# A change to a kernel

A Trainium2 kernel in Tile for eight cores. Each change is traced through the code before it is run; then its result is given, and at the end why.

## The inputs

From the reference program:

~~~python
D_MODEL = 1024
BATCH = 1
SEQ = 1024
DEPTH = 2
CHUNK = 64
Q_BLOCK = 128
EPS = 1e-6
A_HEADS = D_MODEL // 128
A_HEAD_DIM = 64
A_V_DIM = 2 * A_HEAD_DIM
B_HEAD_DIM = 64
B_Q_HEADS = D_MODEL // B_HEAD_DIM
B_KV_HEADS = 4
B_GROUP = B_Q_HEADS // B_KV_HEADS
WINDOW = 128
WINDOW_CHUNKS = WINDOW // CHUNK
D_FF = 4 * D_MODEL
N_A = (DEPTH + 1) // 2
N_B = DEPTH - N_A
kernel_name = "yoco_diffattn_swa_sink_alibi_trunk"
_drawn_inputs = setup_float32
def setup_float32(seed: int = 0) -> dict:
    key = jax.random.key(0)
    ks = jax.random.split(key, 24)
    f32 = jnp.float32
    res_scale = (2.0 * DEPTH) ** -0.5
    def nrm(k, shape, scale):
        return jax.random.normal(k, shape, f32) * scale
    def gain(k, shape):
        return 1.0 + 0.05 * jax.random.normal(k, shape, f32)
    a_qkv_out = 2 * A_HEADS * 2 * A_HEAD_DIM + A_HEADS * A_V_DIM
    return {
        "x": jax.random.normal(ks[0], (BATCH, SEQ, D_MODEL), f32),
        "attn_norm_g": gain(ks[1], (DEPTH, D_MODEL)),
        "mlp_norm_g": gain(ks[2], (DEPTH, D_MODEL)),
        "a_w_qkv": nrm(ks[3], (N_A, D_MODEL, a_qkv_out), D_MODEL ** -0.5),
        "a_q_norm_g": gain(ks[4], (N_A, A_HEAD_DIM)),
        "a_k_norm_g": gain(ks[5], (N_A, A_HEAD_DIM)),
        "a_lambda_q1": nrm(ks[6], (N_A, A_HEAD_DIM), 0.1),
        "a_lambda_k1": nrm(ks[7], (N_A, A_HEAD_DIM), 0.1),
        "a_lambda_q2": nrm(ks[8], (N_A, A_HEAD_DIM), 0.1),
        "a_lambda_k2": nrm(ks[9], (N_A, A_HEAD_DIM), 0.1),
        "a_subln_g": gain(ks[10], (N_A, A_V_DIM)),
        "a_w_o": nrm(ks[11], (N_A, A_HEADS * A_V_DIM, D_MODEL), (A_HEADS * A_V_DIM) ** -0.5 * res_scale),
        "kv_norm_g": gain(ks[12], (D_MODEL,)),
        "w_kv": nrm(ks[13], (D_MODEL, 2 * B_KV_HEADS * B_HEAD_DIM), D_MODEL ** -0.5),
        "kv_k_norm_g": gain(ks[14], (B_HEAD_DIM,)),
        "b_w_q": nrm(ks[15], (N_B, D_MODEL, B_Q_HEADS * B_HEAD_DIM), D_MODEL ** -0.5),
        "b_q_norm_g": gain(ks[16], (N_B, B_HEAD_DIM)),
        "b_sinks": nrm(ks[17], (N_B, B_Q_HEADS), 1.0),
        "b_w_o": nrm(ks[18], (N_B, B_Q_HEADS * B_HEAD_DIM, D_MODEL), (B_Q_HEADS * B_HEAD_DIM) ** -0.5 * res_scale),
        "mlp_w_up": nrm(ks[19], (DEPTH, D_MODEL, D_FF), D_MODEL ** -0.5),
        "mlp_w_down": nrm(ks[20], (DEPTH, D_FF, D_MODEL), D_FF ** -0.5 * res_scale),
    }
def setup_float32(seed=0):
    import zlib
    import numpy as np
    out = dict(_drawn_inputs(seed))
    spreads = {}
    factors = {'a_q_norm_g': 3.183,
     'a_k_norm_g': 2.784,
     'a_lambda_q1': 5.37,
     'a_lambda_k2': 8.0,
     'kv_norm_g': 7.11,
     'kv_k_norm_g': 8.0,
     'b_q_norm_g': 8.0,
     'b_sinks': 8.0}
    for name, (base, spread) in spreads.items():
        noise = np.random.default_rng([zlib.crc32(name.encode()), seed]).standard_normal(out[name].shape)
        drawn = base * np.exp(spread * noise) if base else spread * noise
        out[name] = __import__('jax').numpy.asarray(drawn.astype(out[name].dtype))
    for name, factor in factors.items():
        out[name] = (out[name] * factor).astype(out[name].dtype)
    return out
def setup_inputs():
    return {k: jnp.asarray(v).astype(jnp.bfloat16) for k, v in setup_float32(0).items()}
~~~

## The kernel

This version passes the check below.

~~~python
import contextlib
import math
import numpy as np
import concourse.bass as bass
from concourse import mybir
from concourse.kernels.custom_comms.operand import DstId, remote_transfer
from concourse.libnrt import PhysicalAddress, get_dma_mask_from_physical, logical_to_physical_core_id
BF = mybir.dt.bfloat16
FH = mybir.dt.float16
F32 = mybir.dt.float32
AF = mybir.ActivationFunctionType
ALU = mybir.AluOpType
AX = mybir.AxisListType
G8 = [list(range(8))]
EPS = 1e-6
NEG = -1e30
NB = 9
def input_shard_spec():
    return {}
def kernel(tc, ins, outs):
    nc = tc.nc
    out = outs[0]
    es = contextlib.ExitStack()
    with es:
        cst = es.enter_context(tc.sbuf_pool(name="cst", bufs=1))
        wp = es.enter_context(tc.sbuf_pool(name="wp", bufs=NB))
        ps = es.enter_context(tc.psum_pool(name="ps", bufs=4))
        pbig = es.enter_context(tc.psum_pool(name="pbig", bufs=2))
        act = es.enter_context(tc.sbuf_pool(name="act", bufs=1))
        def sm(dt=F32):
            return ps.tile([128, 512 if dt == F32 else 1024], dt, name="sm")
        def big():
            return pbig.tile([128, 1024], F32, name="big")
        pid = nc.sync.partition_id()
        x = ins["x"]
        pt_cm = tc.sbuf_pool(name="ptA", bufs=2)
        pa_cm = tc.sbuf_pool(name="pa", bufs=1)
        pa = pa_cm.__enter__()
        nc.scalar.preload_act_table_set("natural_log_exp_and_others")
        xr = pa.tile([128, 8, 1024], BF, name="xr")
        wq3 = pa.tile([128, 8, 3, 128], BF, name="wq3")
        wsrc = ins["a_w_qkv"][0].rearrange("(k p) c -> p k c", p=128)
        def ldx(t):
            nc.sync.dma_start(out=xr[:, t, :], in_=x[0, t * 128:(t + 1) * 128, :])
        ident_np = np.eye(128, dtype=np.float32)
        dA = np.abs(np.arange(1024)[None, :] - 896 - np.arange(128)[:, None]).astype(np.float16)
        rr_ = np.arange(128) % 64
        dB = np.abs(64 + rr_[:, None] - np.arange(128)[None, :]).astype(np.float32)
        blk = np.zeros((128, 130), np.float32)
        blk[:64, :64] = 1
        blk[64:, 64:128] = 1
        blk[:64, 128] = 1
        blk[64:, 129] = 1
        cf = np.concatenate([ident_np, dB, blk], axis=1).astype(np.float32)
        t_cf = nc.inline_tensor(cf, name="t_cf")
        t_da = nc.inline_tensor(dA, name="t_da")
        pc = np.zeros((8, 128, 2), np.float32)
        for c in range(8):
            pc[c, :, 0] = 2.0 ** -(c + 1)
        pc[0, :64, 1] = 1e30
        t_pc = nc.inline_tensor(pc, name="t_pc")
        cfs = cst.tile([128, 386], F32, name="cfs")
        das = pa.tile([128, 1024], FH, name="das")
        pcs = cst.tile([128, 2], F32, name="pcs")
        graw = pa.tile([48, 128], BF, name="graw")
        ldx(0)
        nc.scalar.dma_start(out=cfs[:], in_=t_cf[:, :])
        ldx(1)
        dq = nc.scalar
        dq.dma_start(out=graw[0:16, :], in_=ins["attn_norm_g"].rearrange("l (t p) -> (l t) p", p=128))
        dq.dma_start(out=graw[16:32, :], in_=ins["mlp_norm_g"].rearrange("l (t p) -> (l t) p", p=128))
        dq.dma_start(out=graw[32:40, :], in_=ins["kv_norm_g"].rearrange("(t p) -> t p", p=128))
        for r, nm in enumerate(["a_q_norm_g", "a_k_norm_g", "b_q_norm_g"]):
            src = ins[nm][0:1, :]
            dq.dma_start(out=graw[40 + r:41 + r, :].rearrange("o (h d) -> o h d", h=2), in_=src.unsqueeze(1).to_broadcast((1, 2, 64)))
        dq.dma_start(out=graw[43:44, :].rearrange("o (h d) -> o h d", h=2),
                     in_=ins["kv_k_norm_g"].rearrange("(o d) -> o d", o=1).unsqueeze(1).to_broadcast((1, 2, 64)))
        dq.dma_start(out=graw[44:45, :], in_=ins["a_subln_g"][0:1, :])
        for j in range(2):
            nc.sync.dma_start(out=wq3[:, :, j, :], in_=wsrc[:, :, bass.ds(pid * 128 + j * 1024, 128)])
        ldx(2)
        ldx(3)
        nc.sync.dma_start(out=wq3[:, :, 2, :], in_=wsrc[:, :, bass.ds(pid * 128 + 2 * 1024, 128)])
        nc.sync.dma_start(out=pcs[:], in_=t_pc[bass.ds(pid, 1), :, :].rearrange("o p c -> p (o c)"))
        dq.dma_start(out=das[:], in_=t_da[:, :])
        for t in range(4, 8):
            ldx(t)
        xo = cst.tile([128, 1024], BF, name="xo")
        nc.sync.dma_start(out=xo[:], in_=x[0, bass.ds(pid * 128, 128), :])
        dq = nc.gpsimd
        lamr = cst.tile([128, 4, 64], BF, name="lamr")
        for j, nm in enumerate(["a_lambda_q1", "a_lambda_k1", "a_lambda_q2", "a_lambda_k2"]):
            dq.dma_start(out=lamr[:, j, :], in_=ins[nm][0:1, :].to_broadcast((128, 64)))
        sinkb = cst.tile([128, 16], BF, name="sinkb")
        dq.dma_start(out=sinkb[:], in_=ins["b_sinks"][0:1, :].to_broadcast((128, 16)))
        chunks = []
        wo_a = ins["a_w_o"][0].rearrange("(h p) c -> p h c", p=128)
        wo_b = ins["b_w_o"][0].rearrange("(h p) c -> p h c", p=128)
        wkv = ins["w_kv"].rearrange("(k p) c -> p k c", p=128)
        wqb = ins["b_w_q"][0].rearrange("(k p) c -> p k c", p=128)
        ups = [ins["mlp_w_up"][l].rearrange("(k p) c -> p k c", p=128) for l in range(2)]
        dns = [ins["mlp_w_down"][l].rearrange("(k p) c -> p k c", p=128) for l in range(2)]
        idx = {}
        def add(name, src, n):
            idx[name] = len(chunks)
            chunks.append((src, n))
        half = pid % 2
        for j in range(2):
            add(("woa", j), wo_a[:, 4 * j:4 * j + 4, :], (4, 1024))
        for l in range(2):
            for j in range(4):
                add(("up", l, j), ups[l][:, :, bass.ds(half * 2048 + 512 * j, 512)], (8, 512))
            for j in range(4):
                add(("dn", l, j), dns[l][:, bass.ds(half * 16 + 4 * j, 4), :], (4, 1024))
            if l == 0:
                add(("kv", 0), wkv[:, :, :], (8, 512))
                for j in range(2):
                    add(("q", j), wqb[:, :, 512 * j:512 * j + 512], (8, 512))
                for j in range(2):
                    add(("wob", j), wo_b[:, 4 * j:4 * j + 4, :], (4, 1024))
        loaded = {}
        nxt = [0]
        def prefetch(n=1):
            for _ in range(n):
                i = nxt[0]
                if i >= len(chunks):
                    return
                src, (a, b) = chunks[i]
                t = wp.tile([128, 4096], BF, name="w")
                v = t[:].rearrange("p (a b) -> p a b", a=a)
                nc.sync.dma_start(out=v[:, :a // 2, :], in_=src[:, :a // 2, :])
                nc.sync.dma_start(out=v[:, a // 2:, :], in_=src[:, a // 2:, :])
                loaded[i] = v
                nxt[0] += 1
        def W(name):
            return loaded[idx[name]]
        prefetch(NB)
        idb = cst.tile([128, 128], BF, name="idb")
        nc.vector.tensor_copy(idb[:], cfs[:, 0:128])
        idh = cst.tile([128, 128], FH, name="idh")
        nc.vector.tensor_copy(idh[:], cfs[:, 0:128])
        idf = cfs[:, 0:128]
        blkb = cst.tile([128, 130], BF, name="blkb")
        nc.vector.tensor_copy(blkb[:], cfs[:, 256:386])
        ones = cst.tile([128, 128], BF, name="ones")
        nc.vector.memset(ones[:], 1.0)
        epsm = cst.tile([128, 128], BF, name="epsm")
        nc.vector.memset(epsm[:], 64 * EPS / 1024)
        epst = cst.tile([128, 2], F32, name="epst")
        nc.vector.memset(epst[:, 0:1], EPS)
        nc.vector.memset(epst[:, 1:2], EPS * EPS)
        ep1, ep2 = epst[:, 0:1], epst[:, 1:2]
        pt = pt_cm.__enter__()
        xT = pa.tile([128, 8, 1024], BF, name="xT")
        ssx = pa.tile([128, 8], F32, name="ssx")
        rsx = pa.tile([128, 8], F32, name="rsx")
        Gd = pa.tile([128, 8, 128], BF, name="Gd")
        qh = pa.tile([128, 1024], FH, name="qh")
        kh = pa.tile([128, 1024], FH, name="kh")
        V = pa.tile([128, 8, 128], FH, name="V")
        osend = pa.tile([128, 8, 128], FH, name="osend")
        mx = pa.tile([128, 16], F32, name="mx")
        nmx = pa.tile([128, 16], F32, name="nmx")
        sme = pa.tile([128, 16], F32, name="sme")
        rs = pa.tile([128, 16], F32, name="rs")
        def rsqrt_row(dst, src, n, scale, bias):
            t = pt.tile([128, 512], F32, name="ln")
            nc.scalar.activation(t[:, :n], src, AF.Ln, bias=bias, scale=scale)
            nc.scalar.activation(dst, t[:, :n], AF.Exp, scale=-0.5)
        oT_ps = {}
        st_e, st_w, later = {}, {}, []
        GR = [(2, 4), (4, 8), (0, 2)]
        def att_S(i):
            n = (i + 1) * 128
            e = []
            both = big() if i < 4 else None
            for c in range(2):
                S = both[:, 512 * c:512 * c + 512] if i < 4 else big()
                for kb in range(0, n, 512):
                    w = min(512, n - kb)
                    nc.tensor.matmul(S[:, kb:kb + w], lhsT=qh[64 * c:64 * c + 64, i * 128:(i + 1) * 128],
                                     rhs=kh[64 * c:64 * c + 64, kb:kb + w], start=True, stop=True)
                L = pt.tile([128, 1024], F32, name="L")
                col = 2 * i + c
                nc.vector.tensor_tensor_reduce(L[:, :n], S[:, :n], TA[:, 896 - 128 * i:1024], 1.0, 3e38,
                                               ALU.add, ALU.min, mx[:, col:col + 1])
                E = pt.tile([128, 1024], FH, name="E%d" % c)
                nc.scalar.activation(E[:, :n], L[:, :n], AF.Exp, bias=mx[:, col:col + 1], scale=-1.0,
                                     accum_out=sme[:, col:col + 1])
                e.append(E)
            st_e[i] = e
        def att_B(i):
            e = st_e.pop(i)
            dg = pt.tile([128, 2, 128], FH, name="dg")
            nc.vector.reciprocal(rs[:, 2 * i:2 * i + 2], sme[:, 2 * i:2 * i + 2])
            nc.vector.tensor_scalar(dg[:, 0, :], idh[:], rs[:, 2 * i:2 * i + 1], None, ALU.mult)
            nc.vector.tensor_scalar(dg[:, 1, :], idh[:], rs[:, 2 * i + 1:2 * i + 2], nlam[:], ALU.mult, ALU.mult)
            wT = pt.tile([128, 8, 128], FH, name="wT")
            for j0 in range(0, i + 1, 4):
                p = sm()
                m = min(4, i + 1 - j0)
                for j in range(j0, j0 + m):
                    o_ = p[:, (j - j0) * 128:(j - j0 + 1) * 128]
                    nc.tensor.matmul(o_, lhsT=e[0][:, j * 128:(j + 1) * 128], rhs=dg[:, 0, :], start=True, stop=False)
                    nc.tensor.matmul(o_, lhsT=e[1][:, j * 128:(j + 1) * 128], rhs=dg[:, 1, :], start=False, stop=True)
                dst = wT[:, j0:j0 + m, :].rearrange("p a b -> p (a b)")
                if j0 == 0:
                    nc.scalar.copy(dst, p[:, :m * 128])
                else:
                    nc.vector.tensor_copy(dst, p[:, :m * 128])
            st_w[i] = wT
        def att_C(i):
            wT = st_w.pop(i)
            for gi, (a, b) in enumerate(GR):
                if a <= i < b:
                    break
            if gi not in oT_ps:
                oT_ps[gi] = (sm(), [])
            po, done = oT_ps[gi]
            done.append(i)
            o_ = po[:, (i - a) * 128:(i - a + 1) * 128]
            for j in range(i + 1):
                nc.tensor.matmul(o_, lhsT=V[:, j, :], rhs=wT[:, j, :], start=(j == 0), stop=(j == i))
            if len(done) == b - a:
                w = (b - a) * 128
                sq = pt.tile([128, 512], BF, name="sq")
                nc.scalar.activation(sq[:, :w], po[:, :w], AF.Square)
                def fin_o():
                    p2 = sm()
                    nc.tensor.matmul(p2[:, :w], lhsT=ones[:], rhs=sq[:, :w], start=True, stop=True)
                    rr = pt.tile([128, 512], F32, name="rr")
                    rsqrt_row(rr[:, :w], p2[:, :w], w, 1.0 / 128, ep1)
                    nc.vector.scalar_tensor_tensor(osend[:, a:b, :].rearrange("p a b -> p (a b)"), po[:, :w], gk[:, 2:3], rr[:, :w], ALU.mult, ALU.mult)
                later.append(fin_o)
        def flush():
            for f in later:
                f()
            del later[:]
        def ssq(t, eng):
            if eng == 0:
                junk = pt.tile([128, 1024], BF, name="junk")
                nc.scalar.activation(junk[:], xr[:, t, :], AF.Square, accum_out=ssx[:, t:t + 1])
            else:
                junk = pt.tile([128, 1024], BF, name="junk")
                nc.vector.tensor_tensor_reduce(junk[:], xr[:, t, :], xr[:, t, :], 1.0, 0.0, ALU.mult, ALU.add, ssx[:, t:t + 1])
            nc.gpsimd.tensor_scalar(Gd[:, t, :], idf, ssx[:, t:t + 1], 1.0, ALU.mult, ALU.mult)
        def xpair(t0, engs):
            p = pbig.tile([128, 2048], BF, name="big")
            for t in (t0, t0 + 1):
                h = (t - t0) * 1024
                for k in range(8):
                    nc.tensor.transpose(p[:, h + k * 128:h + (k + 1) * 128], xr[:, t, k * 128:(k + 1) * 128], idb[:])
                nc.vector.tensor_copy(xT[:, :, t * 128:(t + 1) * 128], p[:, h:h + 1024].rearrange("p (a b) -> p a b", a=8))
                ssq(t, engs[t - t0])
        def proj_mm(hf, nm):
            sl = slice(hf * 512, hf * 512 + 512)
            p = sm()
            for k in range(8):
                nc.tensor.matmul(p[:], lhsT=wqs[:, k, nm, :], rhs=xT[:, k, sl], start=(k == 0), stop=(k == 7))
            sq = pt.tile([128, 512], BF, name="sq")
            nc.scalar.activation(sq[:], p[:], AF.Square)
            return p, sq
        def proj_norm(hf, nm, p, sq):
            sl = slice(hf * 512, hf * 512 + 512)
            p2 = sm()
            nc.tensor.matmul(p2[:], lhsT=blkb[:, 0:128], rhs=sq[:], start=True, stop=False)
            nc.tensor.matmul(p2[:], lhsT=epsm[:], rhs=Gd[:, 4 * hf:4 * hf + 4, :].rearrange("p a b -> p (a b)"), start=False, stop=True)
            rr = pt.tile([128, 512], F32, name="rr")
            rsqrt_row(rr[:], p2[:], 512, 1.0 / 64, ep2)
            if nm == 0:
                nc.vector.tensor_tensor(qh[:, sl], p[:], rr[:], ALU.mult)
            else:
                nc.vector.scalar_tensor_tensor(kh[:, sl], p[:], gk[:, 0:1], rr[:], ALU.mult, ALU.mult)
        def proj_v(hf):
            rsqrt_row(rsx[:, 4 * hf:4 * hf + 4], ssx[:, 4 * hf:4 * hf + 4], 4, 1.0 / 1024, ep1)
            p = sm()
            for t in range(4):
                for k in range(8):
                    nc.tensor.matmul(p[:, t * 128:(t + 1) * 128], lhsT=xT[:, k, hf * 512 + t * 128:hf * 512 + (t + 1) * 128],
                                     rhs=wqs[:, k, 2, :], start=(k == 0), stop=(k == 7))
            nc.vector.tensor_tensor(V[:, 4 * hf:4 * hf + 4, :], p[:].rearrange("p (a b) -> p a b", a=4),
                                    rsx[:, 4 * hf:4 * hf + 4].unsqueeze(2).to_broadcast((128, 4, 128)), ALU.mult)
        xpair(0, (0, 0))
        pg = sm(BF)
        nc.tensor.transpose(pg[:, 0:45], graw[0:45, :], idb[0:45, 0:45])
        g = cst.tile([128, 48], F32, name="g")
        nc.vector.tensor_copy(g[:, 0:45], pg[:, 0:45])
        gA0, gA1, gM = g[:, 0:8], g[:, 8:16], [g[:, 16:24], g[:, 24:32]]
        gKV = g[:, 32:40]
        gk = cst.tile([128, 4], F32, name="gk")
        nc.vector.scalar_tensor_tensor(gk[:, 0:1], g[:, 40:41], -0.125, g[:, 41:42], ALU.mult, ALU.mult)
        nc.vector.scalar_tensor_tensor(gk[:, 1:2], g[:, 42:43], 0.125, g[:, 43:44], ALU.mult, ALU.mult)
        nc.vector.tensor_scalar(gk[:, 2:3], g[:, 44:45], 0.8, None, ALU.mult)
        TA = pa.tile([128, 1024], F32, name="TA")
        nc.vector.tensor_scalar(TA[:], das[:], pcs[:, 0:1], None, ALU.mult)
        nc.vector.memset(TA[0:64, 960:1024], -NEG)
        lt = cst.tile([128, 64], F32, name="lt")
        ls = cst.tile([128, 4], F32, name="ls")
        for j in range(2):
            nc.vector.tensor_tensor_reduce(lt[:], lamr[:, 2 * j, :], lamr[:, 2 * j + 1, :], 1.0, 0.0,
                                           ALU.mult, ALU.add, ls[:, j:j + 1])
        nc.scalar.activation(ls[:, 2:4], ls[:, 0:2], AF.Exp)
        nlam = cst.tile([128, 1], F32, name="nlam")
        nc.vector.scalar_tensor_tensor(nlam[:], ls[:, 3:4], -0.2, ls[:, 2:3], ALU.add, ALU.subtract)
        sink = cst.tile([128, 16], F32, name="sink")
        nc.vector.tensor_copy(sink[:], sinkb[:])
        wqs = pa.tile([128, 8, 3, 128], FH, name="wqs")
        for k in range(8):
            nc.vector.tensor_scalar(wqs[:, k, 0:2, :], wq3[:, k, 0:2, :], gA0[:, k:k + 1], None, ALU.mult)
        xpair(2, (0, 0))
        for k in range(8):
            nc.vector.tensor_scalar(wqs[:, k, 2, :], wq3[:, k, 2, :], gA0[:, k:k + 1], None, ALU.mult)
        q0 = proj_mm(0, 0)
        k0 = proj_mm(0, 1)
        xpair(4, (0, 1))
        proj_norm(0, 0, *q0)
        proj_norm(0, 1, *k0)
        xpair(6, (0, 1))
        proj_v(0)
        order = [3, 2, 7, 6, 5, 4, 1, 0]
        att_S(3)
        q1 = proj_mm(1, 0)
        k1 = proj_mm(1, 1)
        att_S(2)
        proj_norm(1, 0, *q1)
        att_B(3)
        proj_norm(1, 1, *k1)
        proj_v(1)
        for n in range(8):
            if n:
                att_B(order[n])
            flush()
            if n + 2 < 8:
                att_S(order[n + 2])
            att_C(order[n])
        flush()
        xoT = act.tile([128, 8, 128], BF, name="xoT")
        p = sm(BF)
        for k in range(8):
            nc.tensor.transpose(p[:, k * 128:(k + 1) * 128], xo[:, k * 128:(k + 1) * 128], idb[:])
        nc.vector.tensor_copy(xoT[:].rearrange("p a b -> p (a b)"), p[:])
        oall = act.tile([128, 8, 128], FH, name="oall")
        with tc.collective(replica_groups=G8, shared_outs=[oall[:]], sems=1) as cc:
            (r,) = cc.sems
            cc.remote_dma_broadcast_einops(oall[:], osend[:], remote_sem=r, rearrange="R p S f -> S p R f")
            cc.wait_inc(r, 16, acquire=[oall[:]])
        pt_cm.__exit__(None, None, None)
        pa_cm.__exit__(None, None, None)
        pt = es.enter_context(tc.sbuf_pool(name="ptB", bufs=2))
        mid = es.enter_context(tc.sbuf_pool(name="mid", bufs=1))
        hp = [mid.tile([128, 8, 128], FH, name="hp%d" % l) for l in range(2)]
        rp = [mid.tile([128, 128], F32, name="rp%d" % l) for l in range(2)]
        pr_ = [mid.tile([128, 1024], FH, name="pr%d" % l) for l in range(2)]
        khal = mid.tile([128, 4, 64], FH, name="khal")
        vw = [mid.tile([128, 256], FH, name="vw%d" % c) for c in range(2)]
        every = [mid.tile([128, 8, 256], BF, name="every%d" % n) for n in range(4)]
        cc = es.enter_context(tc.collective(
            replica_groups=G8, sems=12,
            shared_outs=[t[:] for t in hp + rp + pr_ + every] + [khal[:], vw[0][:]]))
        sem = iter(cc.sems)
        def pair_send(dst, src):
            r = next(sem)
            for arm in tc.SwitchCoreId([mybir.EngineType.Pool], n=128):
                me = arm.pa.phys
                to = me ^ 1
                pa_ = PhysicalAddress.from_phys(to)
                cc.remote_dma_fused([remote_transfer(
                    dst_ids=[DstId(rid=pa_.rid, pnc=pa_.pnc)], dma_engine_mask=get_dma_mask_from_physical(me, to),
                    remote_sem=r.sem, src=src, dst=dst)])
            cc.wait_inc(r, 16, acquire=[dst])
        def next_send(dst, src):
            r = next(sem)
            for arm in tc.SwitchCoreId([mybir.EngineType.Pool], n=256):
                lg = arm.logical % 128
                node = arm.node_id_4 & 1
                me = arm.pa.phys
                to = logical_to_physical_core_id(lg - lg % 8 + (lg + 1) % 8, node, trn_type="TRN2")
                pa_ = PhysicalAddress.from_phys(to)
                free = get_dma_mask_from_physical(me, to)
                m = sum(1 << e for e in [e for e in range(16) if free >> e & 1][:8])
                cc.remote_dma_fused([remote_transfer(
                    dst_ids=[DstId(rid=pa_.rid, pnc=pa_.pnc)], dma_engine_mask=m,
                    remote_sem=r.sem, src=src, dst=dst)])
            cc.wait_inc(r, 8, acquire=[dst])
        def fl(t):
            return t.rearrange("p a b -> p (a b)")
        def out_proj(rhs, names, res, dst):
            for q in range(2):
                p = sm()
                for j in range(4):
                    for h in range(8):
                        w = W(names[h // 4])
                        c = (4 * q + j) * 128
                        nc.tensor.matmul(p[:, j * 128:(j + 1) * 128], lhsT=w[:, h % 4, c:c + 128], rhs=rhs[:, h, :],
                                         start=(h == 0), stop=(h == 7))
                nc.vector.tensor_tensor(fl(dst[:, 4 * q:4 * q + 4, :]), p[:], fl(res[:, 4 * q:4 * q + 4, :]), ALU.add)
        def scaled(dst, src, gcol):
            for j in range(8):
                e = nc.gpsimd if j in (2, 5, 7) else nc.vector
                e.tensor_scalar(dst[:, j, :], src[:, j, :], gcol[:, j:j + 1], 1.0, ALU.mult, ALU.mult)
        def sumsq(src):
            sq = mid.tile([128, 8, 128], BF, name="sqx")
            for q in range(2):
                nc.scalar.activation(sq[:, 4 * q:4 * q + 4, :], src[:, 4 * q:4 * q + 4, :], AF.Square)
            return sq
        def rstd_bcast(sq, name):
            p = sm()
            for j in range(8):
                nc.tensor.matmul(p[:, 0:128], lhsT=ones[:], rhs=sq[:, j, :], start=(j == 0), stop=(j == 7))
            rr = mid.tile([128, 128], F32, name=name)
            rsqrt_row(rr[:], p[:, 0:128], 128, 1.0 / 1024, ep1)
            return rr
        def mlp_up(l, xin):
            h = mid.tile([128, 8, 128], FH, name="hT")
            scaled(h, xin, gM[l])
            pair_send(hp[l][:], h[:])
            rr = rstd_bcast(sumsq(xin), "rrm")
            pair_send(rp[l][:], rr[:])
            us = [mid.tile([128, 16, 128], FH, name="u%d" % s_) for s_ in range(2)]
            for j, s_ in ((0, 0), (1, 0), (0, 1), (1, 1), (2, 0), (2, 1), (3, 0), (3, 1)):
                hh, ri = ((h, rr), (hp[l], rp[l]))[s_]
                w = W(("up", l, j))
                p = sm()
                for f in range(4):
                    for k in range(8):
                        nc.tensor.matmul(p[:, f * 128:(f + 1) * 128], lhsT=w[:, k, f * 128:(f + 1) * 128], rhs=hh[:, k, :],
                                         start=(k == 0), stop=(k == 7))
                if s_:
                    prefetch()
                rl = pt.tile([128, 4, 128], FH, name="rl")
                nc.vector.scalar_tensor_tensor(rl[:], p[:].rearrange("p (a b) -> p a b", a=4), 0.0,
                                               ri[:].unsqueeze(1).to_broadcast((128, 4, 128)), ALU.max, ALU.mult)
                nc.scalar.activation(us[s_][:, 4 * j:4 * j + 4, :], rl[:], AF.Square)
            return us
        x1 = mid.tile([128, 8, 128], F32, name="x1")
        out_proj(oall, [("woa", 0), ("woa", 1)], xoT, x1)
        us = mlp_up(0, x1)
        ps_ = mid.tile([128, 1024], FH, name="ps_")
        tsum = mid.tile([128, 1024], F32, name="tsum")
        def down_T(u, last):
            pd = big()
            for j in range(4):
                w = W(("dn", 0, j))
                for c, kk in ([(c, kk) for kk in range(4) for c in range(8)] if j < 3 else
                              [(c, kk) for c in range(8) for kk in range(4)]):
                    st = j == 0 and kk == 0
                    nc.tensor.matmul(pd[:, c * 128:(c + 1) * 128], lhsT=w[:, kk, c * 128:(c + 1) * 128], rhs=u[:, 4 * j + kk, :],
                                     start=st and c % 4 == 0, stop=(j == 3 and kk == 3), skip_group_check=True)
                if last:
                    prefetch()
            return pd
        pd = down_T(us[1], False)
        nc.vector.tensor_copy(ps_[:, 0:512], pd[:, 0:512])
        nc.scalar.copy(ps_[:, 512:1024], pd[:, 512:1024])
        pair_send(pr_[0][:], ps_[:])
        pd = down_T(us[0], True)
        nc.vector.tensor_tensor(tsum[:], fl(x1[:]), pr_[0][:], ALU.add)
        x2 = mid.tile([128, 8, 128], F32, name="x2")
        for q in range(2):
            nc.vector.tensor_tensor(fl(x2[:, 4 * q:4 * q + 4, :]), pd[:, 512 * q:512 * q + 512], tsum[:, 512 * q:512 * q + 512], ALU.add)
        mid_b = tc.sbuf_pool(name="midb", bufs=1)
        mb = mid_b.__enter__()
        Bt = mb.tile([128, 16, 128], F32, name="Bt")
        dBm = mb.tile([128, 128], F32, name="dBm")
        nc.vector.tensor_copy(dBm[:], cfs[:, 128:256])
        nc.vector.tensor_scalar(dBm[:, 0:64], dBm[:, 0:64], pcs[:, 1:2], None, ALU.add)
        for h in range(16):
            nc.vector.tensor_scalar(Bt[:, h, :], dBm[:], -float(2.0 ** (-0.5 * (h + 1))), None, ALU.mult)
        hkv = mb.tile([128, 8, 128], FH, name="hkv")
        scaled(hkv, x2, gKV)
        sq2 = sumsq(x2)
        hq = mb.tile([128, 8, 128], FH, name="hq")
        scaled(hq, x2, gA1)
        rr2 = rstd_bcast(sq2, "rr2")
        pc1 = sm()
        for j in range(8):
            nc.tensor.matmul(pc1[:, 0:1], lhsT=sq2[:, j, :], rhs=ones[:, 0:1], start=(j == 0), stop=(j == 7))
        rc2 = mid.tile([128, 1], F32, name="rc2")
        rsqrt_row(rc2[:], pc1[:, 0:1], 1, 1.0 / 1024, ep1)
        wk = W(("kv", 0))
        pk = sm()
        for gh in range(4):
            for k in range(8):
                for d in range(2):
                    nc.tensor.matmul(pk[64 * d:64 * d + 64, gh * 128:(gh + 1) * 128], lhsT=wk[:, k, gh * 64:gh * 64 + 64],
                                     rhs=hkv[:, k, :], start=(k == 0), stop=(k == 7), skip_group_check=True)
        kb = mb.tile([128, 512], F32, name="kb")
        bc4 = rr2[:].unsqueeze(1).to_broadcast((128, 4, 128))
        nc.vector.tensor_tensor(kb[:].rearrange("p (a b) -> p a b", a=4), pk[:].rearrange("p (a b) -> p a b", a=4), bc4, ALU.mult)
        sqk = pt.tile([128, 512], BF, name="sq")
        nc.scalar.activation(sqk[:], kb[:], AF.Square)
        p2 = sm()
        nc.tensor.matmul(p2[:], lhsT=blkb[:, 0:128], rhs=sqk[:], start=True, stop=True)
        rrk = pt.tile([128, 512], F32, name="rr")
        rsqrt_row(rrk[:], p2[:], 512, 1.0 / 64, ep1)
        kwin = mb.tile([128, 4, 128], FH, name="kwin")
        nc.vector.scalar_tensor_tensor(kwin[:], kb[:].rearrange("p (a b) -> p a b", a=4), gk[:, 1:2],
                                       rrk[:].rearrange("p (a b) -> p a b", a=4), ALU.mult, ALU.mult)
        pv = sm()
        for k in range(8):
            nc.tensor.matmul(pv[:, 0:256], lhsT=hkv[:, k, :], rhs=wk[:, k, 256:512], start=(k == 0), stop=(k == 7))
        nc.vector.tensor_scalar(vw[1][:], pv[:, 0:256], rc2[:], None, ALU.mult)
        nc.vector.tensor_copy(vw[0][64:128, :], vw[1][0:64, :])
        next_send(vw[0][0:64, :], vw[1][64:128, :])
        khs = mb.tile([128, 4, 64], FH, name="khs")
        nc.vector.tensor_copy(khs[:], kwin[:, :, 64:128])
        next_send(khal[:], khs[:])
        prefetch()
        qb = mb.tile([128, 8, 128], FH, name="qb")
        sqq = mb.tile([128, 8, 128], BF, name="sqq")
        for q in range(2):
            w = W(("q", q))
            p = sm()
            for f in range(4):
                for k in range(8):
                    nc.tensor.matmul(p[:, f * 128:(f + 1) * 128], lhsT=w[:, k, f * 128:(f + 1) * 128], rhs=hq[:, k, :],
                                     start=(k == 0), stop=(k == 7))
            nc.vector.tensor_tensor(qb[:, 4 * q:4 * q + 4, :], p[:].rearrange("p (a b) -> p a b", a=4), bc4, ALU.mult)
            nc.scalar.activation(sqq[:, 4 * q:4 * q + 4, :], qb[:, 4 * q:4 * q + 4, :], AF.Square)
        prefetch(2)
        pr = sm()
        for j in range(8):
            nc.tensor.matmul(pr[:, 2 * j:2 * j + 2], lhsT=sqq[:, j, :], rhs=blkb[:, 128:130], start=True, stop=True)
        rq = mid.tile([128, 16], F32, name="rq")
        rsqrt_row(rq[:], pr[:, 0:16], 16, 1.0 / 64, ep1)
        mB = mid.tile([128, 16], F32, name="mB")
        nmB = mid.tile([128, 16], F32, name="nmB")
        sB = mid.tile([128, 16], F32, name="sB")
        sk = mid.tile([128, 16], F32, name="sk")
        oB = mid.tile([128, 8, 128], FH, name="oB")
        Ens = {}
        def swa_S(gh):
            S = big()
            for c, lo, hi in ((1, 0, 128), (0, 64, 128), (0, 0, 64)):
                for j in range(4):
                    h = 4 * gh + j
                    par, tq = h % 2, h // 2
                    o = 512 * par + 128 * (j // 2)
                    pp_ = slice(64 * par, 64 * par + 64)
                    if c == 1:
                        rhs = kwin[pp_, gh, :]
                    else:
                        rhs = kwin[pp_, gh, 0:64] if lo else khal[pp_, gh, :]
                    nc.tensor.matmul(S[64 * c:64 * c + 64, o + lo:o + hi], lhsT=qb[pp_, tq, 64 * c:64 * c + 64],
                                     rhs=rhs, start=True, stop=True)
            L = pt.tile([128, 512], F32, name="L0")
            for j in range(4):
                h = 4 * gh + j
                o = 512 * (h % 2) + 128 * (j // 2)
                nc.vector.scalar_tensor_tensor(L[:, 128 * j:128 * j + 128], S[:, o:o + 128], rq[:, h:h + 1], Bt[:, h, :], ALU.mult, ALU.add)
            hs = slice(4 * gh, 4 * gh + 4)
            nc.vector.tensor_reduce(mB[:, hs], L[:, 0:512].rearrange("p (a b) -> p a b", a=4), AX.X, ALU.max)
            nc.vector.tensor_tensor(mB[:, hs], mB[:, hs], sink[:, hs], ALU.max)
            nc.vector.tensor_scalar(nmB[:, hs], mB[:, hs], -1.0, None, ALU.mult)
            E = pt.tile([128, 512], FH, name="En2")
            for j in range(4):
                h = 4 * gh + j
                nc.scalar.activation(E[:, 128 * j:128 * j + 128], L[:, 128 * j:128 * j + 128], AF.Exp, bias=nmB[:, h:h + 1],
                                     accum_out=sB[:, h:h + 1])
            nc.vector.tensor_tensor(sk[:, hs], sink[:, hs], mB[:, hs], ALU.subtract)
            nc.scalar.activation(sk[:, hs], sk[:, hs], AF.Exp)
            nc.vector.tensor_tensor(sB[:, hs], sB[:, hs], sk[:, hs], ALU.add)
            nc.vector.reciprocal(sB[:, hs], sB[:, hs])
            En = pt.tile([128, 512], FH, name="En")
            for j in range(4):
                h = 4 * gh + j
                nc.vector.tensor_scalar(En[:, 128 * j:128 * j + 128], E[:, 128 * j:128 * j + 128], sB[:, h:h + 1], None, ALU.mult)
            Ens[gh] = En
        def swa_PV(gh):
            En = Ens.pop(gh)
            pp = sm(FH)
            for j in range(4):
                nc.tensor.transpose(pp[:, 128 * j:128 * j + 128], En[:, 128 * j:128 * j + 128], idh[:])
            PT = pt.tile([128, 4, 128], FH, name="PT")
            nc.vector.tensor_copy(fl(PT[:]), pp[:, 0:512])
            po = sm()
            for j in range(4):
                par = j % 2
                for c in range(2):
                    nc.tensor.matmul(po[64 * par:64 * par + 64, 128 * (j // 2) + 64 * c:128 * (j // 2) + 64 * c + 64],
                                     lhsT=vw[c][:, 64 * gh:64 * gh + 64], rhs=PT[:, j, 64 * c:64 * c + 64], start=True, stop=True)
            nc.scalar.copy(fl(oB[:, 2 * gh:2 * gh + 2, :]), po[:, 0:256])
        swa_S(0)
        for gh in range(4):
            if gh < 3:
                swa_S(gh + 1)
            swa_PV(gh)
        x3 = mid.tile([128, 8, 128], F32, name="x3")
        out_proj(oB, [("wob", 0), ("wob", 1)], x2, x3)
        prefetch(2)
        us = mlp_up(1, x3)
        x3r = mid.tile([128, 1024], F32, name="x3r")
        p = big()
        for j in range(8):
            nc.tensor.transpose(p[:, j * 128:(j + 1) * 128], x3[:, j, :], idf)
        for q in range(2):
            nc.scalar.copy(x3r[:, 512 * q:512 * q + 512], p[:, 512 * q:512 * q + 512])
        def down_rows(p, u, lo, n):
            for kt in range(16):
                nc.tensor.matmul(p, lhsT=u[:, kt, :], rhs=W(("dn", 1, kt // 4))[:, kt % 4, lo:lo + n], start=(kt == 0), stop=(kt == 15))
        for n in range(2):
            p = sm()
            down_rows(p[:], us[1], 512 * n, 512)
            if n == 0:
                nc.vector.tensor_copy(ps_[:, 0:512], p[:])
            else:
                nc.scalar.copy(ps_[:, 512:1024], p[:])
        pair_send(pr_[1][:], ps_[:])
        nc.vector.tensor_tensor(x3r[:], x3r[:], pr_[1][:], ALU.add)
        fin = mid.tile([128, 4, 256], BF, name="fin")
        for n in range(4):
            p = sm()
            down_rows(p[:, 0:256], us[0], 256 * n, 256)
            nc.vector.tensor_tensor(fin[:, n, :], p[:, 0:256], x3r[:, 256 * n:256 * n + 256], ALU.add)
            r = next(sem)
            cc.remote_dma_broadcast_einops(every[n][:], fin[:, n, :], remote_sem=r, repeat="R p f -> S p R f")
            cc.wait_inc(r, 16, acquire=[every[n][:]])
            nc.scalar.dma_start(out=out[0].rearrange("(r p) d -> p r d", p=128)[:, :, 256 * n:256 * n + 256], in_=every[n][:])
        mid_b.__exit__(None, None, None)
~~~

## The check

Each version is built for the chip and then run in the instruction-level simulator with its race detector on. The run must end, and the outputs must be finite and agree with the reference within bounds. A version can fail by a data race, a semaphore race, a deadlock, NaN or inf, wrong values, a read of memory that it has not written, or a refusal by the build. The simulator fills memory that was never written with NaN and refuses most reads of bytes that still belong to an earlier tile. Tile gives a tile its slot at its first write; tiles of one tag take their slots in the order in which the code first writes them, while other ready work may be reordered; a deadlock over slots is found when the kernel is built. The race detector takes semaphore waits and drains, with what follows from them, as order. Queue order serves between TensorE's matmuls and transposes, except in the row-tile case below; on another engine it does not order a compute instruction's write after an earlier compute instruction's read, whatever the distance. It also counts as data races, when nothing orders them, two engines on one PSUM bank and 32-partition quadrant, reads included; two matmuls from different row tiles of one tiling mode into one bank and quadrant; and two Pool instructions in which different Q7 cores both read or both write the same 16 partitions, the cores being counted from each operand's start partition. A wait on an engine's compute instruction covers its earlier compute instructions. Most reads of SBUF or PSUM bytes last written under another tensor's name are refused, padding included.

## Change 1, to the kernel above

~~~diff
--- before.py
+++ after.py
@@ -289,7 +289,7 @@
         gKV = g[:, 32:40]
         gk = cst.tile([128, 4], F32, name="gk")
         nc.vector.scalar_tensor_tensor(gk[:, 0:1], g[:, 40:41], -0.125, g[:, 41:42], ALU.mult, ALU.mult)
-        nc.vector.scalar_tensor_tensor(gk[:, 1:2], g[:, 42:43], 0.125, g[:, 43:44], ALU.mult, ALU.mult)
+        nc.vector.scalar_tensor_tensor(gk[:, 1:2], g[:, 42:43], -0.125, g[:, 43:44], ALU.mult, ALU.mult)
         nc.vector.tensor_scalar(gk[:, 2:3], g[:, 44:45], 0.8, None, ALU.mult)
         TA = pa.tile([128, 1024], F32, name="TA")
         nc.vector.tensor_scalar(TA[:], das[:], pcs[:, 0:1], None, ALU.mult)
@@ -382,6 +382,20 @@
                     dst_ids=[DstId(rid=pa_.rid, pnc=pa_.pnc)], dma_engine_mask=m,
                     remote_sem=r.sem, src=src, dst=dst)])
             cc.wait_inc(r, 8, acquire=[dst])
+        def gather(dst, src):
+            r = next(sem)
+            for arm in tc.SwitchCoreId([mybir.EngineType.Pool], n=256):
+                lg = arm.logical % 128
+                me = arm.pa.phys
+                to = logical_to_physical_core_id(lg - lg % 8, arm.node_id_4 & 1, trn_type="TRN2")
+                pa_ = PhysicalAddress.from_phys(to)
+                free = get_dma_mask_from_physical(me, to)
+                m = sum(1 << e for e in [e for e in range(16) if free >> e & 1][:8])
+                cc.remote_dma_fused([remote_transfer(
+                    dst_ids=[DstId(rid=pa_.rid, pnc=pa_.pnc)], dma_engine_mask=m,
+                    remote_sem=r.sem, src=src, dst=dst[:, lg % 8, :])])
+                if lg % 8 == 0:
+                    cc.wait_inc(r, 64, acquire=[dst[:]])
         def fl(t):
             return t.rearrange("p a b -> p (a b)")
         def out_proj(rhs, names, res, dst):
@@ -391,7 +405,7 @@
                     for h in range(8):
                         w = W(names[h // 4])
                         c = (4 * q + j) * 128
-                        nc.tensor.matmul(p[:, j * 128:(j + 1) * 128], lhsT=w[:, h % 4, c:c + 128], rhs=rhs[:, h, :],
+                        nc.tensor.matmul(p[:, j * 128:(j + 1) * 128], lhsT=w[:, h % 4, c:c + 128], rhs=rhs(h),
                                          start=(h == 0), stop=(h == 7))
                 nc.vector.tensor_tensor(fl(dst[:, 4 * q:4 * q + 4, :]), p[:], fl(res[:, 4 * q:4 * q + 4, :]), ALU.add)
         def scaled(dst, src, gcol):
@@ -433,50 +447,48 @@
                 nc.scalar.activation(us[s_][:, 4 * j:4 * j + 4, :], rl[:], AF.Square)
             return us
         x1 = mid.tile([128, 8, 128], F32, name="x1")
-        out_proj(oall, [("woa", 0), ("woa", 1)], xoT, x1)
+        out_proj(lambda h: oall[:, h, :], [("woa", 0), ("woa", 1)], xoT, x1)
         us = mlp_up(0, x1)
         ps_ = mid.tile([128, 1024], FH, name="ps_")
         tsum = mid.tile([128, 1024], F32, name="tsum")
         def down_T(u, last):
-            pd = big()
+            pd = [sm(), sm()]
             for j in range(4):
                 w = W(("dn", 0, j))
                 for c, kk in ([(c, kk) for kk in range(4) for c in range(8)] if j < 3 else
                               [(c, kk) for c in range(8) for kk in range(4)]):
                     st = j == 0 and kk == 0
-                    nc.tensor.matmul(pd[:, c * 128:(c + 1) * 128], lhsT=w[:, kk, c * 128:(c + 1) * 128], rhs=u[:, 4 * j + kk, :],
+                    nc.tensor.matmul(pd[c // 4][:, c % 4 * 128:(c % 4 + 1) * 128], lhsT=w[:, kk, c * 128:(c + 1) * 128], rhs=u[:, 4 * j + kk, :],
                                      start=st and c % 4 == 0, stop=(j == 3 and kk == 3), skip_group_check=True)
                 if last:
                     prefetch()
             return pd
         pd = down_T(us[1], False)
-        nc.vector.tensor_copy(ps_[:, 0:512], pd[:, 0:512])
-        nc.scalar.copy(ps_[:, 512:1024], pd[:, 512:1024])
+        nc.vector.tensor_copy(ps_[:, 0:512], pd[0][:])
+        nc.scalar.copy(ps_[:, 512:1024], pd[1][:])
         pair_send(pr_[0][:], ps_[:])
         pd = down_T(us[0], True)
         nc.vector.tensor_tensor(tsum[:], fl(x1[:]), pr_[0][:], ALU.add)
         x2 = mid.tile([128, 8, 128], F32, name="x2")
         for q in range(2):
-            nc.vector.tensor_tensor(fl(x2[:, 4 * q:4 * q + 4, :]), pd[:, 512 * q:512 * q + 512], tsum[:, 512 * q:512 * q + 512], ALU.add)
+            nc.vector.tensor_tensor(fl(x2[:, 4 * q:4 * q + 4, :]), pd[q][:], tsum[:, 512 * q:512 * q + 512], ALU.add)
         mid_b = tc.sbuf_pool(name="midb", bufs=1)
         mb = mid_b.__enter__()
         Bt = mb.tile([128, 16, 128], F32, name="Bt")
         dBm = mb.tile([128, 128], F32, name="dBm")
         nc.vector.tensor_copy(dBm[:], cfs[:, 128:256])
-        nc.vector.tensor_scalar(dBm[:, 0:64], dBm[:, 0:64], pcs[:, 1:2], None, ALU.add)
         for h in range(16):
-            nc.vector.tensor_scalar(Bt[:, h, :], dBm[:], -float(2.0 ** (-0.5 * (h + 1))), None, ALU.mult)
+            nc.vector.tensor_scalar(Bt[:, h, :], dBm[:], float(2.0 ** (-0.5 * (h + 1))), None, ALU.mult)
+            nc.vector.tensor_scalar(Bt[0:64, h, 0:64], Bt[0:64, h, 0:64], pcs[0:64, 1:2], None, ALU.add)
+        nsink = mid.tile([128, 16], F32, name="nsink")
+        nc.vector.tensor_scalar(nsink[:], sink[:], -1.0, None, ALU.mult)
+        def v4(t):
+            return t.rearrange("p (a b) -> p a b", a=4)
         hkv = mb.tile([128, 8, 128], FH, name="hkv")
         scaled(hkv, x2, gKV)
         sq2 = sumsq(x2)
         hq = mb.tile([128, 8, 128], FH, name="hq")
         scaled(hq, x2, gA1)
-        rr2 = rstd_bcast(sq2, "rr2")
-        pc1 = sm()
-        for j in range(8):
-            nc.tensor.matmul(pc1[:, 0:1], lhsT=sq2[:, j, :], rhs=ones[:, 0:1], start=(j == 0), stop=(j == 7))
-        rc2 = mid.tile([128, 1], F32, name="rc2")
-        rsqrt_row(rc2[:], pc1[:, 0:1], 1, 1.0 / 1024, ep1)
         wk = W(("kv", 0))
         pk = sm()
         for gh in range(4):
@@ -484,50 +496,59 @@
                 for d in range(2):
                     nc.tensor.matmul(pk[64 * d:64 * d + 64, gh * 128:(gh + 1) * 128], lhsT=wk[:, k, gh * 64:gh * 64 + 64],
                                      rhs=hkv[:, k, :], start=(k == 0), stop=(k == 7), skip_group_check=True)
+        rr2 = rstd_bcast(sq2, "rr2")
+        pc1 = sm()
+        for j in range(8):
+            nc.tensor.matmul(pc1[:, 0:1], lhsT=sq2[:, j, :], rhs=ones[:, 0:1], start=(j == 0), stop=(j == 7))
+        rc2 = mid.tile([128, 1], F32, name="rc2")
+        rsqrt_row(rc2[:], pc1[:, 0:1], 1, 1.0 / 1024, ep1)
         kb = mb.tile([128, 512], F32, name="kb")
         bc4 = rr2[:].unsqueeze(1).to_broadcast((128, 4, 128))
-        nc.vector.tensor_tensor(kb[:].rearrange("p (a b) -> p a b", a=4), pk[:].rearrange("p (a b) -> p a b", a=4), bc4, ALU.mult)
+        nc.vector.tensor_tensor(v4(kb[:]), v4(pk[:]), bc4, ALU.mult)
         sqk = pt.tile([128, 512], BF, name="sq")
         nc.scalar.activation(sqk[:], kb[:], AF.Square)
-        p2 = sm()
-        nc.tensor.matmul(p2[:], lhsT=blkb[:, 0:128], rhs=sqk[:], start=True, stop=True)
-        rrk = pt.tile([128, 512], F32, name="rr")
-        rsqrt_row(rrk[:], p2[:], 512, 1.0 / 64, ep1)
-        kwin = mb.tile([128, 4, 128], FH, name="kwin")
-        nc.vector.scalar_tensor_tensor(kwin[:], kb[:].rearrange("p (a b) -> p a b", a=4), gk[:, 1:2],
-                                       rrk[:].rearrange("p (a b) -> p a b", a=4), ALU.mult, ALU.mult)
         pv = sm()
         for k in range(8):
             nc.tensor.matmul(pv[:, 0:256], lhsT=hkv[:, k, :], rhs=wk[:, k, 256:512], start=(k == 0), stop=(k == 7))
         nc.vector.tensor_scalar(vw[1][:], pv[:, 0:256], rc2[:], None, ALU.mult)
         nc.vector.tensor_copy(vw[0][64:128, :], vw[1][0:64, :])
         next_send(vw[0][0:64, :], vw[1][64:128, :])
+        qf = [mb.tile([128, 512], F32, name="qf%d" % q) for q in range(2)]
+        qb = [mb.tile([128, 4, 128], FH, name="qb%d" % q) for q in range(2)]
+        kwin = mb.tile([128, 4, 128], FH, name="kwin")
         khs = mb.tile([128, 4, 64], FH, name="khs")
-        nc.vector.tensor_copy(khs[:], kwin[:, :, 64:128])
-        next_send(khal[:], khs[:])
-        prefetch()
-        qb = mb.tile([128, 8, 128], FH, name="qb")
-        sqq = mb.tile([128, 8, 128], BF, name="sqq")
-        for q in range(2):
+        def q_mm(q):
             w = W(("q", q))
             p = sm()
             for f in range(4):
                 for k in range(8):
                     nc.tensor.matmul(p[:, f * 128:(f + 1) * 128], lhsT=w[:, k, f * 128:(f + 1) * 128], rhs=hq[:, k, :],
                                      start=(k == 0), stop=(k == 7))
-            nc.vector.tensor_tensor(qb[:, 4 * q:4 * q + 4, :], p[:].rearrange("p (a b) -> p a b", a=4), bc4, ALU.mult)
-            nc.scalar.activation(sqq[:, 4 * q:4 * q + 4, :], qb[:, 4 * q:4 * q + 4, :], AF.Square)
-        prefetch(2)
-        pr = sm()
-        for j in range(8):
-            nc.tensor.matmul(pr[:, 2 * j:2 * j + 2], lhsT=sqq[:, j, :], rhs=blkb[:, 128:130], start=True, stop=True)
-        rq = mid.tile([128, 16], F32, name="rq")
-        rsqrt_row(rq[:], pr[:, 0:16], 16, 1.0 / 64, ep1)
+            nc.vector.tensor_tensor(v4(qf[q][:]), v4(p[:]), bc4, ALU.mult)
+            sq = pt.tile([128, 512], BF, name="sq")
+            nc.scalar.activation(sq[:], qf[q][:], AF.Square)
+            return sq
+        def head_norm(dst, src, sq, gain):
+            p2 = sm()
+            nc.tensor.matmul(p2[:], lhsT=blkb[:, 0:128], rhs=sq[:], start=True, stop=True)
+            r_ = pt.tile([128, 512], F32, name="rr")
+            rsqrt_row(r_[:], p2[:], 512, 1.0 / 64, ep1)
+            if gain is None:
+                nc.vector.tensor_tensor(fl(dst), src, r_[:], ALU.mult)
+            else:
+                nc.vector.scalar_tensor_tensor(fl(dst), src, gain, r_[:], ALU.mult, ALU.mult)
+        s0 = q_mm(0)
+        head_norm(kwin[:], kb[:], sqk, gk[:, 1:2])
+        nc.vector.tensor_copy(khs[:], kwin[:, :, 64:128])
+        next_send(khal[:], khs[:])
+        s1 = q_mm(1)
+        head_norm(qb[0][:], qf[0][:], s0, None)
+        head_norm(qb[1][:], qf[1][:], s1, None)
+        prefetch(3)
         mB = mid.tile([128, 16], F32, name="mB")
-        nmB = mid.tile([128, 16], F32, name="nmB")
         sB = mid.tile([128, 16], F32, name="sB")
         sk = mid.tile([128, 16], F32, name="sk")
-        oB = mid.tile([128, 8, 128], FH, name="oB")
+        oB = [mid.tile([128, 4, 128], FH, name="oB%d" % q) for q in range(2)]
         Ens = {}
         def swa_S(gh):
             S = big()
@@ -541,30 +562,30 @@
                         rhs = kwin[pp_, gh, :]
                     else:
                         rhs = kwin[pp_, gh, 0:64] if lo else khal[pp_, gh, :]
-                    nc.tensor.matmul(S[64 * c:64 * c + 64, o + lo:o + hi], lhsT=qb[pp_, tq, 64 * c:64 * c + 64],
+                    nc.tensor.matmul(S[64 * c:64 * c + 64, o + lo:o + hi], lhsT=qb[tq // 4][pp_, tq % 4, 64 * c:64 * c + 64],
                                      rhs=rhs, start=True, stop=True)
             L = pt.tile([128, 512], F32, name="L0")
             for j in range(4):
                 h = 4 * gh + j
                 o = 512 * (h % 2) + 128 * (j // 2)
-                nc.vector.scalar_tensor_tensor(L[:, 128 * j:128 * j + 128], S[:, o:o + 128], rq[:, h:h + 1], Bt[:, h, :], ALU.mult, ALU.add)
+                nc.vector.tensor_tensor_reduce(L[:, 128 * j:128 * j + 128], S[:, o:o + 128], Bt[:, h, :], 1.0, 3e38,
+                                               ALU.add, ALU.min, mB[:, h:h + 1])
             hs = slice(4 * gh, 4 * gh + 4)
-            nc.vector.tensor_reduce(mB[:, hs], L[:, 0:512].rearrange("p (a b) -> p a b", a=4), AX.X, ALU.max)
-            nc.vector.tensor_tensor(mB[:, hs], mB[:, hs], sink[:, hs], ALU.max)
-            nc.vector.tensor_scalar(nmB[:, hs], mB[:, hs], -1.0, None, ALU.mult)
+            nc.vector.tensor_tensor(mB[:, hs], mB[:, hs], nsink[:, hs], ALU.min)
+            nc.vector.tensor_tensor(sk[:, hs], mB[:, hs], nsink[:, hs], ALU.subtract)
             E = pt.tile([128, 512], FH, name="En2")
+            nc.scalar.activation(sk[:, hs], sk[:, hs], AF.Exp)
             for j in range(4):
                 h = 4 * gh + j
-                nc.scalar.activation(E[:, 128 * j:128 * j + 128], L[:, 128 * j:128 * j + 128], AF.Exp, bias=nmB[:, h:h + 1],
-                                     accum_out=sB[:, h:h + 1])
-            nc.vector.tensor_tensor(sk[:, hs], sink[:, hs], mB[:, hs], ALU.subtract)
-            nc.scalar.activation(sk[:, hs], sk[:, hs], AF.Exp)
+                nc.scalar.activation(E[:, 128 * j:128 * j + 128], L[:, 128 * j:128 * j + 128], AF.Exp, bias=mB[:, h:h + 1],
+                                     scale=-1.0, accum_out=sB[:, h:h + 1])
             nc.vector.tensor_tensor(sB[:, hs], sB[:, hs], sk[:, hs], ALU.add)
             nc.vector.reciprocal(sB[:, hs], sB[:, hs])
             En = pt.tile([128, 512], FH, name="En")
             for j in range(4):
                 h = 4 * gh + j
-                nc.vector.tensor_scalar(En[:, 128 * j:128 * j + 128], E[:, 128 * j:128 * j + 128], sB[:, h:h + 1], None, ALU.mult)
+                e_ = nc.vector if j < 2 else nc.gpsimd
+                e_.tensor_scalar(En[:, 128 * j:128 * j + 128], E[:, 128 * j:128 * j + 128], sB[:, h:h + 1], 1.0, ALU.mult, ALU.mult)
             Ens[gh] = En
         def swa_PV(gh):
             En = Ens.pop(gh)
@@ -579,14 +600,14 @@
                 for c in range(2):
                     nc.tensor.matmul(po[64 * par:64 * par + 64, 128 * (j // 2) + 64 * c:128 * (j // 2) + 64 * c + 64],
                                      lhsT=vw[c][:, 64 * gh:64 * gh + 64], rhs=PT[:, j, 64 * c:64 * c + 64], start=True, stop=True)
-            nc.scalar.copy(fl(oB[:, 2 * gh:2 * gh + 2, :]), po[:, 0:256])
+            nc.scalar.copy(fl(oB[gh // 2][:, 2 * (gh % 2):2 * (gh % 2) + 2, :]), po[:, 0:256])
         swa_S(0)
         for gh in range(4):
             if gh < 3:
                 swa_S(gh + 1)
             swa_PV(gh)
         x3 = mid.tile([128, 8, 128], F32, name="x3")
-        out_proj(oB, [("wob", 0), ("wob", 1)], x2, x3)
+        out_proj(lambda h: oB[h // 4][:, h % 4, :], [("wob", 0), ("wob", 1)], x2, x3)
         prefetch(2)
         us = mlp_up(1, x3)
         x3r = mid.tile([128, 1024], F32, name="x3r")
@@ -612,8 +633,6 @@
             p = sm()
             down_rows(p[:, 0:256], us[0], 256 * n, 256)
             nc.vector.tensor_tensor(fin[:, n, :], p[:, 0:256], x3r[:, 256 * n:256 * n + 256], ALU.add)
-            r = next(sem)
-            cc.remote_dma_broadcast_einops(every[n][:], fin[:, n, :], remote_sem=r, repeat="R p f -> S p R f")
-            cc.wait_inc(r, 16, acquire=[every[n][:]])
+            gather(every[n], fin[:, n, :])
             nc.scalar.dma_start(out=out[0].rearrange("(r p) d -> p r d", p=128)[:, :, 256 * n:256 * n + 256], in_=every[n][:])
         mid_b.__exit__(None, None, None)
~~~

### Trace

1. Hunks in order.
 - `gk[:, 1:2]` changes sign to -0.125, which touches the key gain of layer B.
 - New `gather(dst, src)`: one semaphore per call, a Pool switch with 256 arms, 8 engines per sender, destination `dst[:, lg % 8, :]` on the group's core 0, and a wait of 64 only where `lg % 8 == 0`.
 - `out_proj` takes `rhs(h)`, a callable.
 - `down_T` uses two `sm()` tiles in place of one `big()`.
 - `Bt` turns positive, its mask is added per head, and `nsink` and `v4` are new.
 - `pk` moves before `rstd_bcast`. `rq`, `sqq` and `nmB` go. `qf`, split `qb`, `q_mm` and `head_norm` come. `prefetch` becomes one call of 3.
 - `swa_S` works on negated logits, and half of `En` is written by Pool. `oB` is split.
 - The final broadcast and its wait are replaced by `gather(every[n], fin[:, n, :])`.

2. Signs. Do the negated logits give the same softmax? `kwin` carries -0.125, so `S` is minus the score. `Bt` is plus slope times distance, so `L` is minus the biased score. The reduce with `ALU.min` from 3e38 gives `mB` = -max. `nsink` = -sink, and `ALU.min` of the two is -max(max, sink). `sk` = mB - nsink = sink - max, then Exp. `E` = exp(-L + mB) = exp(score - max). The mask adds `pcs[0:64, 1:2]`, 1e30 for partitions 0 to 63 on core 0 only, to columns 0:64; the old line added it to all 128 partitions, but `pc[0, :64, 1]` is zero elsewhere. exp(-1e30) is 0, and the sum still holds the other columns and the sink. The values agree.

3. Query norm. `qf[q]` is p times rr2. Its squares go through `blkb[:, 0:128]`, which sums each 64-row half and puts the sum on every row of the half. `rsqrt_row` uses 1/64 and `ep1`, as `rq` did. Multiplying into `qb` before the product replaces multiplying `S` by `rq`. Index: tq = h // 2; h=0 gives qb[0][:, 0], h=7 gives qb[0][:, 3], h=15 gives qb[1][:, 3]. Each `qb[q]` has 4 blocks of 128, in bounds and in the old order.

4. `oB`. gh=0 writes oB[0][:, 0:2], gh=1 oB[0][:, 2:4], gh=3 oB[1][:, 2:4]. The reader takes oB[h // 4][:, h % 4]. All eight blocks are written before `out_proj` reads them, and the `oall` lambda is the old slice.

5. `down_T` in PSUM. Each `sm` tile is 2 KiB, one bank. At j=0, kk=0, c=0 starts pd[0] and c=4 starts pd[1]; c=1..3 and 5..7 carry no start. The Trainium skill says on the PSUM page that a first_mm matmul clears the bits of its whole bank in the quadrants written, and that a later write without it overwrites where the bit is clear. Here the start is the first matmul in each bank, so the other columns overwrite and kk=1 accumulates. Slots: two tiles for u[1], two for u[0], of four. For u[1] the reads are pd[0] by VectorE and pd[1] by ScalarE, in separate banks.

6. `sm` slots after the move. First writes run pk, rstd p, pc1, pv, then q0's p. The fifth needs one release: rstd's p is read by Ln on ScalarE, which needs nothing later on TensorE. pk goes after `kb`, which needs only `rr2`. Can a cycle form? The tiles are consumed by operations that precede the next allocation, so no.
 The `sq` tag has 2 slots and three tiles: `sqk`, s0, s1. `head_norm(kwin…)` reads `sqk` before `q_mm(1)` writes s1, so the third gets its slot.

7. Weights. Chunk numbers: woa 0-1, up0 2-5, dn0 6-9, kv 10, q 11-12, wob 13-14, up1 15-18, dn1 19-22. Nine, then four in `mlp_up(0)` (9-12), then four in `down_T` (13-16). `prefetch(3)` loads 17-19 into the slots of dn0's last two chunks and kv, all read by then. The next `prefetch(2)` loads 20 and 21 after q0 and q1, and chunk 22 follows in `mlp_up(1)`. Every W is loaded before use.

8. Operands. The Pool `tensor_scalar` on `En` reads `E` and `sB` and writes `En`, all SBUF from partition 0, so no PSUM operand and matching core partitions. `Bt[0:64, h, 0:64]` is updated in place with `pcs[0:64]`, same start quadrant. `pcs`, `sink` and `cfs` are all written earlier. Space grows by about 2 KiB (qf 4 KiB in, sqq 2 KiB out), which is small.

9. Semaphore count. `pair_send` takes 3 per layer, so 6; `next_send` 2; `gather` 4. That is 12 against `sems=12`. On core 0, does 64 match? Eight senders with 8 engines each, core 0 sending to itself included, give 64, and the wait asks for the whole total, so no partial set meets it. What `get_dma_mask_from_physical(me, me)` holds is not printed.

10. The gather's destination. Who writes `every[n]` on cores 1 to 7? For n=0, core 3: `to = logical_to_physical_core_id(lg - lg % 8, …)` is core 0, so its block goes to core 0's `every[0][:, 3, :]`. Core 7 likewise sends to core 0. No arm names any other destination, so on cores 1 to 7 no local or remote write reaches `every[0]`, and the same holds for n=1, 2 and 3. The removed `remote_dma_broadcast_einops(every[n][:], …)` was the only writer there, and its wait ran on every core.

11. Do those cores read it? The line after the call is unguarded: `nc.scalar.dma_start(out=out[0]…[:, :, 256 * n:256 * n + 256], in_=every[n][:])`. It stands outside the switch and outside `if lg % 8 == 0`. So cores 1 to 7 copy all 128 x 8 x 256 elements of a tile that nobody wrote there. Could it pass as harmless because only core 0's output is compared? The printed lines do not show which cores' outputs are compared, but the check refuses the read itself.

12. What those bytes hold. `pa` and `ptA` are closed before `ptB` and `mid` open, so `mid` lies over their range. `ptB` takes about 22 KiB, then hp, rp, pr, khal and vw about 11 KiB, then `every` 16 KiB, so `every` falls roughly 33 to 49 KiB in. `pa` holds xr 16, wq3 6, xT 16, TA 4, wqs 6 KiB and more, above 60 KiB. If the pools are laid out in that order, the bytes still carry `pa` names on cores 1 to 7; any that nothing wrote are NaN fill. Either way it is a read of unwritten or foreign bytes. It is not a race, because no second access exists on those cores.

13. Weighing. The arithmetic, PSUM, slot and semaphore changes close. The remaining fault is certain on every schedule: at the first `gather`, seven of eight cores send `every[0]` to `out` without it having been written. Stale or never-written memory is the forecast, with NaN in the outputs as the alternative form if the simulator lets the copy through. A pass would need the check to ignore both the read and the outputs of cores 1 to 7.

Verdict before the run: it reads memory that it has not written, or goes out of bounds (chance of passing: 14 in 100).

### Result

The version read memory that it had not written, or went out of bounds.

~~~text
concourse.bass_interp.WorkerFailure: Worker process crashed during simulation: 3 (exit code 1)
Worker 3 raised RuntimeError: Attempt to read data for sbuf tensor every0_830 (id: 139) accessed memory that's potentially conflicting with
- xT_195 (line 154, id: 30)
~~~

## Trying a fix

Steps 10 to 12: worker 3 reads `every0_830`, which no arm of `gather` fills outside core 0, and finds the bytes of `xT_195`. A repair must fill all four `every[n]` on every core that stores `out`; guarding the store would leave seven outputs unwritten.

~~~diff
--- before.py
+++ after.py
@@ -385,16 +385,6 @@
         def gather(dst, src):
             r = next(sem)
-            for arm in tc.SwitchCoreId([mybir.EngineType.Pool], n=256):
-                lg = arm.logical % 128
-                me = arm.pa.phys
-                to = logical_to_physical_core_id(lg - lg % 8, arm.node_id_4 & 1, trn_type="TRN2")
-                pa_ = PhysicalAddress.from_phys(to)
-                free = get_dma_mask_from_physical(me, to)
-                m = sum(1 << e for e in [e for e in range(16) if free >> e & 1][:8])
-                cc.remote_dma_fused([remote_transfer(
-                    dst_ids=[DstId(rid=pa_.rid, pnc=pa_.pnc)], dma_engine_mask=m,
-                    remote_sem=r.sem, src=src, dst=dst[:, lg % 8, :])])
-                if lg % 8 == 0:
-                    cc.wait_inc(r, 64, acquire=[dst[:]])
+            cc.remote_dma_broadcast_einops(dst[:], src, remote_sem=r, repeat="R p f -> S p R f")
+            cc.wait_inc(r, 16, acquire=[dst[:]])
         def fl(t):
             return t.rearrange("p a b -> p (a b)")
~~~

Each core pushes its `fin[:, n, :]` to all eight, so every `every[n]` is filled everywhere, and the count of 16 orders the store to `out` behind it. `gather` still takes four semaphores, keeping the total at 12, and no space is added. The transfer is the form that passed before. What remains is a fault elsewhere in the change that the crash hid, such as a race in the reordered norms or the Pool half of `En`; the trace found none. Chance of passing: 88 in 100.

The patched version passed the check.

The pass bears out the fault: filling `every[n]` on each core ends the forbidden read. The patched version was not run on a chip. It cures the fault but gives up the gather to core 0, which now only keeps its name. Confining the store to core 0 is another place to mend. The other hunks passed together, not singly.

## Why change 1 failed

A declared count delivers nothing. `wait_inc` only announces a gain, and the join pads the arms that announced none up to the largest total, 64. The unguarded store was therefore released on the seven other cores without data, and the check's text refuses a read of bytes last written under another tensor's name.

On a chip, cores 1 to 7 would store stale bytes to their `out`. Whether those outputs are used is not printed, so harm is unclear (not run). In the starting kernel, the broadcast's push to every core and its declared 16 protected the same DMA line.

The trace in hindsight. Steps 10 and 11 decided it.

Three side remarks are false. Step 6, "consumed by operations that precede the next allocation": `pk` is read by `kb` only after `rstd_bcast` and `pc1` have taken two more `sm` tiles, and the four slots cover that. Step 10, "its wait ran on every core": `cc.wait_inc` executes nothing by default; it declared 16 on every core and held later users of `every[n]`. Step 12, "no second access exists on those cores": the same bytes were written and read earlier as `xT`.

Recounted and right: 12 semaphores, 8 x 8 = 64, chunks 0 to 22, `ptB` 22 KiB, and 10.5 KiB of `mid` before `every`. If the tiles are packed in code order, this puts `every0` at 32.5 to 36.5 KiB, inside `xT` at about 24.25 to 40.25, which agrees with the message.

The result settles step 12's alternative: old bytes, not NaN. The patched version leaves two points open, since it sends no gather and stores on every core: step 9's self-send mask, and step 11's doubt about which cores' outputs are compared.

To carry over. When a broadcast to all cores becomes a gather to one core, check that every later read of the destination is confined to the core that receives it, or that the other cores' buffers are written in some other way.
